# A change to a kernel

A Trainium2 kernel in raw Bass. Each change is traced through the code before it is run; then its result is given, and at the end why.

## The inputs

From the reference program:

~~~python
D_MODEL = 2048
BATCH = 1
SEQ = 256
DEPTH = 2
HEAD_DIM = 128
MIX_WIDTH = 2048
Q_BLOCK = 128
ROPE_THETA = 10000.0
EPS = 1e-6
MASKED = -1e30
FORCED = 1e9
NSA_HEADS = 8
NSA_KV_GROUPS = 2
NSA_CMP_LEN = 32
NSA_CMP_STRIDE = 16
NSA_CMP_HIDDEN = 256
NSA_SEL_LEN = 64
NSA_SEL_TOPN = 16
NSA_WINDOW = 512
DIFF_HEADS = 4
DIFF_QK_DIM = 64
DIFF_V_DIM = 128
DSA_HEADS = 12
DSA_KV_HEADS = 4
IDX_HEADS = 16
IDX_DIM = 64
DSA_TOPK_MAX = 256
MEM_HEADS = 4
MEM_LEN = 256
EVEN_SPLITS = (
    NSA_HEADS * HEAD_DIM,
    6 * NSA_KV_GROUPS * HEAD_DIM,
    NSA_HEADS * 3,
    NSA_HEADS * HEAD_DIM,
    DIFF_HEADS * 2 * DIFF_QK_DIM,
    DIFF_HEADS * 2 * DIFF_QK_DIM,
    DIFF_HEADS * DIFF_V_DIM,
    DIFF_HEADS * DIFF_V_DIM,
    MEM_HEADS * HEAD_DIM,
    MEM_HEADS * HEAD_DIM,
)
EVEN_IN = sum(EVEN_SPLITS)
ODD_IN = sum(ODD_SPLITS)
DEPTH_2 = 1
POOL_WIDTH = 1024
POOL_WINDOWS = (2, 4, 8, 16)
POOL_GROUPS = len(POOL_WINDOWS)
POOL_GROUP = POOL_WIDTH // POOL_GROUPS
def setup_inputs(seed=0):
    out = dict(first_inputs(seed))
    for name, value in second_inputs(seed + 1).items():
        if name != "x":
            out[name + "_2"] = value
    return out
def setup_inputs(seed=0):
    import zlib
    import numpy as np
    out = dict(_drawn_inputs(seed))
    spreads = {}
    factors = {'norm_gain': 3.049,
     'mem_norm_gain': 8.0,
     'mem_qk_gain': 8.0,
     'nsa_qk_gain': 8.0,
     'diff_qk_gain': 5.539,
     'diff_lambda': 7.103,
     'diff_subln_gain': 6.381,
     'dsa_qk_gain': 8.0,
     'g_mix_2': 4.806,
     'g_cross_2': 8.0,
     'g_mem_2': 8.0,
     'g_ffn_2': 64.0,
     'g_final_2': 7.839}
    for name, (base, spread) in spreads.items():
        noise = np.random.default_rng([zlib.crc32(name.encode()), seed]).standard_normal(out[name].shape)
        drawn = base * np.exp(spread * noise) if base else spread * noise
        out[name] = __import__('jax').numpy.asarray(drawn.astype(out[name].dtype))
    for name, factor in factors.items():
        out[name] = (out[name] * factor).astype(out[name].dtype)
    return out
~~~

## The kernel

This version passes the check below. Parts that the changes do not touch are left out, as marked.

~~~python
import math
from contextlib import ExitStack
import concourse.bass as bass
from concourse import mybir
import numpy as np
F32 = mybir.dt.float32
F32R = mybir.dt.float32r
BF16 = mybir.dt.bfloat16
I32 = mybir.dt.int32
U32 = mybir.dt.uint32
ALU = mybir.AluOpType
ACT = mybir.ActivationFunctionType
AX = mybir.AxisListType.X
P = 128
D = 2048
S = 256
NT = S // P
KC = D // P
DH = 128
# ... lines 20 to 22 left out
RAW = 4
COLS = 512
# ... lines 25 to 28 left out
OI, OZ, OM, ODD_IN = 2560, 3664, 5200, 6224
# ... lines 30 to 41 left out
    out["rope128"] = tiled(rot(t, 64, 10000.0))
# ... lines 43 to 75 left out
def build_in(nc, A, out, ctx):
    def sb(name, shape, dt=F32):
        return ctx.enter_context(nc.sbuf_tensor(name, shape, dt))
    def sem(name):
        return ctx.enter_context(nc.semaphore(name))
    ps = ctx.enter_context(nc.psum_tensor("ps", [P, 8, 512], F32))
# ... lines 82 to 84 left out
    hT_hi, hT_lo = hT[:, :, 0], hT[:, :, 1]
# ... lines 86 to 91 left out
    work = sb("work", [P, WORK])
# ... lines 93 to 97 left out
    small = sb("small", [P, 256])
    def W(off, *shape):
        n = int(np.prod(shape))
        assert off + n <= WORK, (off, shape)
        v = work[:, off:off + n]
        if len(shape) == 2:
            v = v.rearrange("p (a b) -> p a b", a=shape[0])
        elif len(shape) == 3:
            v = v.rearrange("p (a b c) -> p a b c", a=shape[0], b=shape[1])
        return v
# ... lines 108 to 111 left out
    evac_act = sem("evac_act")
    evac_dve = sem("evac_dve")
# ... lines 114 to 116 left out
    norm_r = sem("norm_r")
# ... lines 118 to 125 left out
    sq_ready = sem("sq_ready")
    sq_free = sem("sq_free")
# ... lines 128 to 153 left out
    x_in = sem("x_in")
    fin_in = sem("fin_in")
    fin_sum = sem("fin_sum")
    fin_var = sem("fin_var")
    fin_sd = sem("fin_sd")
    dve_out = sem("dve_out")
    mix_hi = sem("mix_hi")
    gelu_done = sem("gelu_done")
    sums_done = sem("sums_done")
    cmp_ready = sem("cmp_ready")
    comp_mm = sem("comp_mm")
    comp_soft = sem("comp_soft")
    comp_exp = sem("comp_exp")
    comp_turned = sem("comp_turned")
# ... lines 168 to 185 left out
    class Gemm:
        def __init__(self, w, c0, c1, dst, step=COLS, order=(0, 1, 2, 3)):
            self.step, self.order = step, order
            self.first = len(items) // 4
            self.dst = dst
            self.widths = []
            self.act0, self.dve0 = evacs[-1]
            self.adds = dst is None
            for c in range(c0, c1, step):
# ... lines 195 to 197 left out
                for j in order if c == c0 else range(4):
                    at = 4 * KC // 4 * P * c + j * P * 4 * n
                    items.append(Item(w[at:at + P * 4 * n].rearrange("(p x) -> p x", p=P), (4, n)))
    class OutGemm:
        def __init__(self, w, parts, columns):
            self.first, self.parts = len(items) // 4, parts
            self.act0, self.dve0 = evacs[-1]
            self.steps = [[(j, c, j == part[0], j == part[-1]) for c in cols for j in part]
                          for part, cols in zip(parts, columns)]
            for j, c, _, _ in self.steps[0] + self.steps[1]:
                at = 4 * KC // 4 * P * COLS * c + j * P * 4 * COLS
                items.append(Item(w[at:at + P * 4 * COLS].rearrange("(p x) -> p x", p=P), (4, COLS)))
# ... lines 210 to 220 left out
    A_PROJ = W(11520, NT, 3608)
    AQT, AKT = W(4096, 8, S), W(6144, 4, S)
    RAWT, WINDOWS = W(10240, 4, S), Y[:, :, 0:1024]
    SCR = 18736
# ... lines 225 to 230 stand in the diff
        return A[f"{name}.{k}"]
    g_memkv = [None, None]
    g_m = [None, None]
    g_out = [None, None]
# ... lines 235 to 250 left out
    g_c = Gemm(part("odd_w", 0), 0, OI, C_PROJ)
# ... lines 252 to 255 left out
    g_out2 = OutGemm(part("w_out_2", 0), ((0, 1), (2, 3)), ((0, 1, 2, 3), (0, 1, 2, 3)))
    XKV = W(4096, NT, 1024)
    XQ = W(6144, NT, 512)
    MIXT, WPOOL, POOLM = W(12288, 8, S), W(14336, 8, S), W(16384, 8, S)
# ... lines 260 to 288 left out
    class Turn:
        def __init__(self, blocks, split=False, dve_only=False):
            self.first, self.blocks, self.split = len(turn_counts) - 1, blocks, split
            for b, (_, outs) in enumerate(blocks):
# ... lines 293 to 296 left out
                elif (self.first + b) % 2 == 0 and not dve_only:
# ... lines 298 to 300 left out
    def head_turn(srcs, dst, scale=None):
# ... lines 302 to 326 left out
    def heads_of(t, c0, n, dh=DH):
        return [t[:, :, c0 + h * dh:c0 + (h + 1) * dh] for h in range(n)]
    def plain_units(n_heads, qT, kT, vs, dst, mask=None, causal_keys=False, kind="plain", gate=None):
        us = []
        for t in range(NT):
            for h in range(0, n_heads, 2):
                us.append(dict(tile=t, nk=(t + 1) if causal_keys else NT, kind=kind,
# ... lines 334 to 336 left out
                               dst=dst(t, h), gate=None if gate is None else gate(t, h)))
# ... lines 338 to 480 left out
    def _(sp):
# ... lines 482 to 484 left out
        for n in range(n_static):
# ... lines 486 to 492 left out
            dst = raw[:, n % RAW, 0:it.size]
            sp.dma_start(dst, it.src).then_inc(landed[n % RAW], 16)
# ... lines 495 to 520 left out
    AT_RAW, AT_K, AT_K_ROOTS, AT_K_HEADS = 13, 17, 19, 20
    AT_B_SQUARES, AT_B_ROOTS, AT_B_HEADS, AT_B_TURN, AT_B, AT_BLK = 24, 26, 27, 31, 35, 36
    AT_CH, AT_SUB, AT_SUB_ROOTS, AT_SUB_HEADS, AT_KCN, AT_ROWS = 47, 48, 49, 50, 49, 52
    AT_CMP, AT_CMP_ROOTS, AT_CMP_HEADS, AT_KCT, AT_GATES, AT_QK = 51, 54, 55, 57, 58, 60
# ... lines 525 to 531 stand in the diff
            self.sq = 0
            self.pairs = 0
            self.hands = 0
        def done(self, ins):
# ... lines 536 to 538 left out
        def meet(self):
            self.arrive()
            self.wait_all()
# ... lines 542 to 546 left out
        def begin(self, g):
            self.slot, self.base = -1, g if isinstance(g, int) else 4 * g.first
        def until(self, slot):
            while self.slot < slot:
                yield
        def meet_at(self, slot):
            self.arrive()
            yield from self.until(slot)
            self.wait_all()
        def pair_at(self, slot):
            self.pairs += 1
            self.eng.drain().then_inc(both, 1)
            yield from self.until(slot)
            self.eng.wait_ge(both, 2 * self.pairs)
# ... lines 561 to 569 left out
        def side(self, program, n):
            if program is not None:
                self.slot = n - self.base
                next(program, None)
        def rest(self, program):
            self.slot = 10 ** 6
# ... lines 576 to 578 left out
    def _(pe):
        st = Steps(pe, None)
        turns = {}
        def turn_pair(name):
# ... lines 583 to 597 left out
            if name in ("x1", "x2"):
                pe.wait_ge(evac_dve, g_out[name == "x2"].dve0 + 4 + pair + 1)
            if name == "x3":
                pe.wait_ge(evac_dve, g_out2.dve0 + 8)
            next(steps)
            turns[name][1] += 1
        def gemm(g, side=None, turned=None, turning=None):
            n_full = sum(w == g.step for w in g.widths)
            def group(i, q, width, turned=None, turning=None, order=(0, 1, 2, 3)):
                par = (g.first + q) % 2
                for j in range(4):
# ... lines 609 to 612 left out
                    for k in range(4):
                        c = 4 * order[j] + k
                        for t in range(NT):
                            o = ps[:, 2 * par + t, 0:width]
                            hi, lo = hT_hi[:, c, t * P:(t + 1) * P], hT_lo[:, c, t * P:(t + 1) * P]
# ... lines 618 to 627 left out
                    if side is not None:
                        st.side(side, 4 * (g.first + i) + j)
            def emptied(i):
                if not isinstance(i, int) or g.dve0 + i - 1 > 0:
                    if not g.adds:
                        pe.wait_ge(evac_act, i + (g.act0 - 1))
                    pe.wait_ge(evac_dve, i + (g.dve0 - 1))
            pairs = n_full // 2 if n_full >= 4 and side is None and not turned and not turning else 0
            if pairs:
                first = 0
                if g.dve0 < 3:
# ... lines 639 to 650 left out
        def out_part(g, p, rows=None, ahead=0, turning=None, side=None):
# ... lines 652 to 655 left out
            for m, (j, c, begins, ends) in enumerate(steps):
                n = first + m
                if begins:
                    pe.wait_ge(evac_act, g.act0 - (n_sum == 0))
                    pe.wait_ge(evac_dve, g.dve0 + n_sum - 1)
                if rows:
                    pe.wait_ge(turn_dve, turn_counts[plan[rows].first + 2 * g.parts[p].index(j) + 2][1])
                pe.wait_ge(lo_done, n + 1)
                for k in range(4):
                    for t in range(NT):
                        o = ps[:, 2 * ((g.first + n_sum) % 2) + t, :]
                        hi, lo = hT_hi[:, 4 * j + k, t * P:(t + 1) * P], hT_lo[:, 4 * j + k, t * P:(t + 1) * P]
                        wh, wl = w_hi[:, n % 2, k * COLS:(k + 1) * COLS], w_lo[:, n % 2, k * COLS:(k + 1) * COLS]
                        pe.matmul(o, hi, wh, start=begins and k == 0, stop=False)
# ... lines 670 to 696 left out
        def scores(n):
# ... lines 698 to 701 left out
            for i in range(2):
                o = ps[:, u["bank"], i * w:(i + 1) * w]
                if u["mask"] is not None:
# ... lines 705 to 764 left out
        def cross_side():
            yield
            pe.wait_ge(evac_act, g_xk.act0 + 1)
            pe.wait_ge(evac_dve, g_xk.dve0 + 1)
# ... lines 769 to 781 left out
        def cmp_gemm(side):
            for j in range(2):
                pe.wait_ge(evac_act, cmp_act0 - 1 + j)
                pe.wait_ge(evac_dve, cmp_dve0 - 1 + j)
# ... lines 786 to 800 left out
        def first_side():
            yield from memory_side(0)
            yield from st.until(AT_RAW)
            pe.wait_ge(evac_act, g_akv.act0 + 1)
            pe.wait_ge(evac_dve, g_akv.dve0 + 1)
# ... lines 806 to 816 left out
            pe.wait_ge(evac_act, cmp_act0 + 2)
# ... lines 818 to 880 left out
        def index_side():
            yield from memory_side(1)
            yield from st.until(AT_TURN + 1)
# ... lines 884 to 887 left out
            yield from st.until(AT_SCORES)
# ... lines 889 to 918 left out
        pe.wait_ge(evac_dve, g_out[0].dve0 + 4)
# ... lines 920 to 926 left out
        gemm(g_c, side)
# ... lines 928 to 938 left out
        st.begin(g_in2)
        gemm(g_in2, side, turned="x2")
        st.rest(side)
        st.meet()
        for g in range(4):
            for e in range(2):
                for c in range(2):
                    pe.matmul(ps[:, g, e * S:(e + 1) * S], WPOOL[:, 2 * g + c, e * P:(e + 1) * P], MIXT[:, 2 * g + c],
                              start=(c == 0), stop=(c == 1))
        st.meet()
        st.meet()
        side = dilated_side()
        st.begin(g_out2)
        out_part(g_out2, 0, side=side)
        st.rest(side)
        st.meet()
        out_part(g_out2, 1, rows="y2", ahead=2, turning=("mem2", (3, 5, 6)))
        gemm(g_xk, turned="mem2")
# ... lines 957 to 968 left out
        for j in range(4):
            n = 4 * co_first + j
            pe.wait_ge(lo_done, n + 1)
            for t in range(NT):
                o = ps[:, 2 * (j % 2) + t, :]
                if j >= 2 and t == 0:
                    pe.wait_ge(evac_dve, co_dve0 + j - 1)
                for k in range(4):
                    hi, lo = hT_hi[:, k, t * P:(t + 1) * P], hT_lo[:, k, t * P:(t + 1) * P]
# ... lines 978 to 986 left out
        pe.wait_ge(evac_dve, co_dve0 + 4)
        scaled_pair(0)
        scaled_pair(1)
        def key_scores(g):
            if g == 0:
                turned(plan["sk"])
            pe.wait_ge(evac_act, pq_act0 + g + 1)
            pe.wait_ge(evac_dve, pq_dve0 + g + 1)
# ... lines 995 to 1003 left out
        for g in range(4):
            if g >= 2:
                pe.wait_ge(evac_act, pq_act0 + g - 1)
                pe.wait_ge(evac_dve, pq_dve0 + g - 1)
            for j in range(4):
# ... lines 1009 to 1012 left out
                for k in range(4):
                    for c in range(4):
# ... lines 1015 to 1019 left out
                        pe.matmul(o, w_hi[:, n % 2, a:a + P], hT_hi[:, kc], start=first, stop=False,
# ... lines 1021 to 1142 left out
    SS, RR, NEG, RSUM, RINV, LAMC, M8 = 0, 64, 132, 140, 148, 156, 168
# ... lines 1144 to 1146 left out
    def hv(ap, h):
        return ap.rearrange("p (h d) -> p h d", h=h)
    def head_jobs(t, c0, n, dh, g, scale=1.0, rope=True, step=None):
# ... lines 1150 to 1152 left out
    SCALE = DH ** -0.5
# ... lines 1154 to 1159 left out
    ROPE_A = W(24240, NT, 256)
    J_c = head_jobs(C_PROJ, 0, 12, DH, 0, SCALE, step=6) + head_jobs(C_PROJ, 1536, 4, DH, 1)
    ROPE = ROPE_A
    ROPE64 = W(23440, NT, 128)
    ROPE_IN = W(14496, NT, 256)
    ROPE64_IN = W(21632, NT, 128)
    @block.scalar
    def _(act):
        st = Steps(act, act_step)
# ... lines 1169 to 1171 left out
        def load(dst, src):
            act.dma_start(dst, src).then_inc(late_in, 16)
            late[0] += 16
        def loaded():
            act.wait_ge(late_in, late[0])
        def split(q, s, size):
# ... lines 1178 to 1180 left out
            act.activation(w_hi[:, s % 2, 0:size], raw[:, s, 0:size], ACT.Copy).then_inc(hi_done, 1)
# ... lines 1182 to 1198 left out
        def gemm(g, side=None, turned=None, turning=None, rows=None):
            def evac(i):
# ... lines 1201 to 1204 left out
                dst = g.dst[1 + i][:, 0, 0:w] if isinstance(g.dst, tuple) else g.dst[:, 0, i * g.step:i * g.step + w]
                act.wait_ge(norm_r, norms[0])
                act.activation(dst, ps[:, 2 * par, 0:w], ACT.Copy, scale=sm(NR)).then_inc(evac_act, 1)
# ... lines 1208 to 1221 left out
        def out_part(g, p, rows=None, fore=0, turning=None, side=None):
# ... lines 1223 to 1235 left out
        def norm_part(rows, slot, short):
            for t in range(NT):
                if slot == (0 if short else 1 + t):
                    act.activation(Y[:, t], rows[:, t], ACT.Square, accum_out=sm(NSUM + t)).then_inc(norm_sum, 1)
                    norms[0] += t
            if slot == (2 if short else 4):
# ... lines 1242 to 1246 left out
        def turn_steps(T):
            for b, (srcs, outs) in enumerate(T.blocks):
                n = T.first + b
                if T.split:
                    act.wait_ge(turn_ready, n + 1)
                    for hi, lo, (c0, c1), gain in outs:
                        act.activation(hi, ps[:, 4 + n % 4, c0:c1], ACT.Copy,
                                       scale=1.0 if gain is None else gain).then_inc(turn_act, 1)
                elif n % 2 == 0:
                    act.wait_ge(turn_ready, n + 1)
                    for dst, (r0, r1), (c0, c1), scale in outs:
                        src = ps[r0:r1, 4 + n % 4, c0:c1]
                        if len(dst.shape) == 3:
                            src = src.rearrange("p (a b) -> p a b", a=dst.shape[1])
                        act.activation(dst, src, ACT.Copy, scale=scale or 1.0).then_inc(turn_act, 1)
# ... lines 1262 to 1266 left out
        def attend_steps(T):
            N = len(T.units)
            lag = 2 if T.aside and T.rework else 1
            for r in range(N + lag):
# ... lines 1271 to 1281 left out
                if r >= lag:
# ... lines 1283 to 1285 left out
                    act.wait_ge(t_ready, n + 1)
                    if n >= 2:
                        act.wait_ge(o_ready, n - 1)
                    pt = 6 if T.aside else 6 + n % 2
# ... lines 1290 to 1301 stand in the diff
                sqs[0] += 1
                if j % 2 == 1:
                    yield
        def qk(jobs, tables=(), mid=None, end=None):
            for _ in squares(jobs):
# ... lines 1307 to 1309 left out
            for dst, src in tables:
                load(dst, src)
            tot = sum(j[1] for j in jobs)
            act.activation(sm(SS, tot), sm(SS, tot), ACT.Sqrt)
            if mid:
                mid()
# ... lines 1316 to 1322 left out
        def gain_rows(pairs):
            for slot, ap in pairs:
                load(gsm[:, slot, 0:ap.shape[-1]], ap.partition_broadcast(P))
        def keys_side():
            act.wait_ge(evac_dve, g_memkv[1].dve0 + 2)
            yield from squares(J_mk)
            yield from st.until(AT_MK_ROOTS - 1)
            yield from st.pair_at(AT_MK_ROOTS)
            tot = sum(j[1] for j in J_mk)
            act.activation(sm(SS, tot), sm(SS, tot), ACT.Sqrt)
            yield from st.pair_at(AT_MK_HEADS)
            yield from st.pair_at(AT_MK_TURN)
# ... lines 1335 to 1340 left out
        def memory_side(l):
            loaded()
            act.wait_ge(evac_dve, g_m[l].dve0 + 2)
            yield from squares(J_mq)
            yield from st.pair_at(AT_MEM_ROOTS)
            tot = sum(j[1] for j in J_mq)
            act.activation(sm(SS, tot), sm(SS, tot), ACT.Sqrt)
            if l == 0:
# ... lines 1349 to 1351 left out
                load(LAM.rearrange("p a b -> p (a b)"),
                     A["diff_lambda"][0].rearrange("a b -> (a b)").partition_broadcast(P))
                load(ROPE64, A["rope64"])
                load(ROPE_A, A["rope128"])
                load(PET, A["pe_t"])
                load(W2, A["cmp_w2"])
                load(ROPE_C, A["rope_cmp"])
                load(VIS, A["cmp_vis"])
            yield from st.pair_at(AT_MEM_HEADS)
            silu(M_PROJ[:, :, 512:1024])
            loaded()
            yield from st.pair_at(AT_MEM_TURN)
# ... lines 1364 to 1369 left out
        def block(m):
            if m >= 2:
                act.wait_ge(item_used, 4 * cmp_first + m - 1)
            act.activation(c_hi[:, m % 2], WINDOWS[:, m // 4, m % 4 * S:(m % 4 + 1) * S], ACT.Copy).then_inc(blk_hi, 1)
        def first_side():
# ... lines 1375 to 1381 left out
            act.wait_ge(evac_dve, g_akv.dve0 + 3)
# ... lines 1383 to 1389 left out
            act.wait_ge(evac_dve, g_b.dve0 + 2)
# ... lines 1391 to 1429 left out
            yield from st.pair_at(AT_CMP)
            yield from squares(J_cmp_aq)
            yield from st.until(AT_CMP_ROOTS - 1)
            yield from st.pair_at(AT_CMP_ROOTS)
            tot = sum(j[1] for j in J_cmp_aq)
            act.activation(sm(SS, tot), sm(SS, tot), ACT.Sqrt)
# ... lines 1436 to 1439 left out
            yield from st.pair_at(AT_CMP_HEADS)
# ... lines 1441 to 1443 left out
            act.wait_ge(evac_dve, g_gz.dve0 + 3)
# ... lines 1445 to 1449 left out
        def compressed(r):
# ... lines 1451 to 1453 left out
            if r == 6:
                act.wait_ge(comp_mm, 2)
                act.activation(PCT, ps[:, 3, 0:2 * P].rearrange("p (t k) -> p t k", t=NT), ACT.Copy
# ... lines 1457 to 1464 left out
        def pool_side():
# ... lines 1466 to 1473 left out
            for b in range(2):
                act.activation(MIXT[:, 2 * b:2 * b + 2], ps[:, 4 + b, :].rearrange("p (a t) -> p a t", a=2), ACT.Copy)
            load(COUNT, A["dil_count"])
            load(W(16896, NT, S), A["dil_mask"])
# ... lines 1478 to 1482 left out
        def index_side():
            yield from memory_side(1)
            yield from st.until(AT_ROPE - 1)
            loaded()
            yield from st.pair_at(AT_ROPE)
            yield from st.until(AT_TURN - 1)
            yield from st.pair_at(AT_TURN)
            yield from st.until(AT_TURN + 1)
            yield from turn_steps(plan["iq"])
            yield from turn_steps(plan["ik"])
            yield from st.until(AT_SCORES)
            for v in range(16):
                act.wait_ge(rel_ready, v + 1)
# ... lines 1496 to 1507 stand in the diff
            tot = sum(j[1] for j in J_c)
            act.activation(sm(SS, tot), sm(SS, tot), ACT.Sqrt)
            yield from st.pair_at(AT_HEADS)
            yield from st.until(AT_C_SILU)
            act.wait_ge(evac_dve, g_cz.dve0 + 3)
# ... lines 1513 to 1515 left out
        load(ident[:], A["ident"])
        load(gains[:], A["gains"])
# ... lines 1518 to 1522 left out
        act.activation(sm(144), sm(145), ACT.Copy)
# ... lines 1524 to 1539 left out
        def hidden(j):
            act.wait_ge(item_used, 4 * cmp_first + 4 * j + 4)
            act.activation(CH[0:32, j], ps[0:32, 2 * ((cmp_first + j) % 2), 0:CMP_HID], ACT.Silu).then_inc(evac_act, 1)
# ... lines 1543 to 1556 left out
        load(MK[1], mk_kept)
        load(MV[1], mv_kept)
        gain_rows([(3, A["mem_qk_gain"][1, 0]), (0, A["dsa_qk_gain"][0, 0]), (1, A["dsa_qk_gain"][0, 1])])
        load(ROPE64_IN, A["rope64"])
# ... lines 1561 to 1565 left out
        gemm(g_c, side)
# ... lines 1567 to 1575 left out
        load(WPOOL.rearrange("p (g c) e -> p g c e", g=4), A["w_pool_2"][0].rearrange("g (c p) e -> p g c e", p=P))
        load(POOLM, A["pool"].rearrange("p s g t -> p (s g) t"))
        load(sm(176, 8), A["pool_scale_2"])
        act.dma_start(posi[:], A["positions_2"]).then_inc(late_in, 16)
        late[0] += 16
        load(inv2[:], A["inv2"])
        out_part(g_out[1], 1, rows="y1b", fore=2, turning=("x2", (5, 9, 10)))
        side = pool_side()
        st.begin(g_in2)
        gemm(g_in2, side, turned="x2", rows=x)
        st.rest(side)
        st.meet()
        st.meet()
        for c in range(8):
            act.activation(hT_hi[:, c], ps[:, c // 2, (c % 2) * S:(c % 2 + 1) * S], ACT.Copy,
                           scale=sm(176 + c)).then_inc(mix_hi, 1)
        st.meet()
        side = dilated_side()
        st.begin(g_out2)
        out_part(g_out2, 0, side=side)
        st.rest(side)
        st.meet()
        out_part(g_out2, 1, rows="y2", fore=2, turning=("mem2", (3, 5, 6)))
        gemm(g_xk, turned="mem2", rows=Y)
# ... lines 1600 to 1611 left out
        load(IOTA, A["iota"])
        for j in range(2):
            load(SKN[:, j], A["sub_keys"][j])
        def squared(j):
            act.wait_ge(evac_dve, co_dve0 + j + 1)
# ... lines 1617 to 1629 left out
        def scale_rows(q):
            act.activation(Y[:, 0, q * 512:(q + 1) * 512], x[:, 0, q * 512:(q + 1) * 512], ACT.Copy, scale=sm(NR)
# ... lines 1632 to 1638 left out
        def pq_evac(g):
            act.wait_ge(item_used, 4 * (pq_first + g) + 4)
            act.activation(PQT[:, 4 * g:4 * g + 2], ps[:, 2 * (g % 2), :].rearrange("p (a t) -> p a t", a=2),
                           ACT.Copy).then_inc(evac_act, 1)
        def take_scores(g):
            act.wait_ge(key_ready, 2 * g + 1)
            act.activation(SC[:, 0, 4 * g:4 * g + 4], ps[:, 4 + 2 * g % 4, :].rearrange("p (a t) -> p a t", a=4),
                           ACT.Copy).then_inc(key_act, 1)
# ... lines 1647 to 1680 left out
        def high(i, s, q):
            if not isinstance(i, int) or 4 * i + s >= 2 or q > HALVED and s == 1:
                act.wait_ge(item_used, 4 * i + (v_first[q] + s - 1))
            act.activation(c_hi[:, s % 2], CTS[q % 2][:, bass.ds(4 * i + s, 1)].rearrange("p a t -> p (a t)"),
                           ACT.Copy).then_inc(c_hi_done, 1)
# ... lines 1686 to 1696 left out
        def half_high(i, s, k, j):
# ... lines 1698 to 1701 left out
            act.activation(c_hi[:, j], CTS[HALVED % 2][:, bass.ds(8 * i + (2 * s + j), 1)].rearrange("p a t -> p (a t)"),
                           ACT.Copy).then_inc(c_hi_done, 1)
# ... lines 1704 to 1753 left out
        for t in range(NT):
            act.wait_ge(fin_r, t + 1)
            act.wait_ge(fin_mul, 2 * t + 2)
            act.activation(x[:, t, 0:1024], XG[:, t], ACT.Copy, scale=sm(136 + t)).then_inc(act_out, 1)
# ... lines 1758 to 1769 left out
    def _(dve):
        st = Steps(dve, dve_step)
# ... lines 1772 to 1775 left out
        def split(q, s, size):
            dve.wait_ge(hi_done, 4 * q + (s + 1))
            dve.tensor_tensor(w_lo[:, s % 2, 0:size], raw[:, s, 0:size], w_hi[:, s % 2, 0:size].bitcast(F32),
                              ALU.subtract).then_inc(lo_done, 1)
# ... lines 1780 to 1796 left out
        def gemm(g, side=None, turned=None, turning=None, normed=False):
            def evac(i):
# ... lines 1799 to 1804 left out
                else:
                    dst = g.dst[1 + i][:, 1, 0:w] if isinstance(g.dst, tuple) else g.dst[:, 1, i * g.step:i * g.step + w]
                    e = dve.tensor_scalar(dst, ps[:, 2 * par + 1, 0:w], sm(NR + 1), None, ALU.mult)
                e.then_inc(evac_dve, 1)
# ... lines 1809 to 1822 left out
        def out_part(g, p, rows=None, fore=0, turning=None, side=None):
            first, sum0, steps = g.part(p)
            n_sum = sum0
            def evac(m):
# ... lines 1827 to 1830 left out
                e.then_inc(evac_dve, 1)
# ... lines 1832 to 1857 left out
        def turn_steps(T):
            for b, (srcs, outs) in enumerate(T.blocks):
                n = T.first + b
                if T.split:
                    for m, (hi, lo, (c0, c1), gain) in enumerate(outs):
                        dve.wait_ge(turn_act, turn_counts[n + 1][0])
                        src = ps[:, 4 + n % 4, c0:c1]
                        if gain is None:
                            dve.tensor_tensor(lo, src, hi.bitcast(F32), ALU.subtract).then_inc(turn_dve, 1)
                        else:
                            dve.scalar_tensor_tensor(out=lo, in0=src, scalar=gain, in1=hi.bitcast(F32),
                                                     op0=ALU.mult, op1=ALU.subtract).then_inc(turn_dve, 1)
                elif n % 2 == 1:
                    dve.wait_ge(turn_ready, n + 1)
                    for dst, (r0, r1), (c0, c1), scale in outs:
# ... lines 1873 to 1875 left out
                        if scale:
                            dve.tensor_scalar(dst, src, scale, None, ALU.mult).then_inc(turn_dve, 1)
                        else:
                            dve.tensor_copy(dst, src).then_inc(turn_dve, 1)
# ... lines 1880 to 1884 left out
        def attend_steps(T):
            N = len(T.units)
            lag = 2 if T.aside and not T.rework else 3
            for r in range(N + lag):
                if r < N:
# ... lines 1890 to 1892 left out
                    dve.tensor_reduce(sm(NEG + 2 * (n % 4), 2), hv(ps[:, units[n]["bank"], 0:2 * w], 2), AX, ALU.max,
                                      negate=True).then_inc(m_ready, 1)
                if 1 <= r <= N:
# ... lines 1896 to 1899 left out
                    if u["kind"] == "dilated":
# ... lines 1901 to 1903 left out
                        dve.tensor_reduce(sm(RSUM + c, 2), pb, AX, ALU.add).then_inc(a_ready, 1)
# ... lines 1905 to 1918 left out
                if r >= lag:
# ... lines 1920 to 1924 left out
                    o = hv(ps[:, 7 if T.aside else n % 2, 0:nv * P], nv)
                    if u["kind"] == "gated" and not u["sets"]:
                        for i in range(2):
                            y = u["dst"][:, i * P:(i + 1) * P]
                            e = dve.scalar_tensor_tensor(out=y, in0=o[:, i], scalar=sm(RINV + c + i), in1=y,
                                                         op0=ALU.mult, op1=ALU.add)
                    elif u["kind"] == "diff":
                        e = dve.tensor_copy(u["dst"], o[:, 0])
                    else:
                        e = dve.tensor_tensor(hv(u["dst"], 2), o,
# ... lines 1935 to 1941 left out
        def rotate_steps(src, dst, n, dh, C, Sn, r=None, rows=P):
            half = dh // 2
            if r is not None:
                na = hv(W(TA, n * dh)[0:rows], n)
                done(dve.tensor_tensor(na, src, r.unsqueeze(2).broadcast_to([rows, n, dh]), ALU.mult))
            else:
                na = src
            nb = hv(W(TB_, n * dh)[0:rows], n)
            nc_ = hv(W(TA, n * dh)[0:rows], n) if r is None else dst
            def b(ap, w):
                return ap.unsqueeze(1).broadcast_to([rows, n, w])
            dve.tensor_tensor(nb[:, :, 0:half], na[:, :, half:dh], b(Sn[:, 0:half], half), ALU.mult)
            dve.tensor_tensor(nb[:, :, half:dh], na[:, :, 0:half], b(Sn[:, half:dh], half), ALU.mult)
            if n * dh > 512:
                yield
            done(dve.tensor_tensor(nc_, na, b(C, dh), ALU.mult))
            done(dve.tensor_tensor(dst, nc_, nb, ALU.add))
# ... lines 1959 to 1972 stand in the diff
                if len(offs) % 2 == 0:
                    yield
            dve.wait_ge(sq_free, sqs[0])
            for (src, n, dh, *_), o in zip(jobs, offs):
                rows = src.shape[0]
                v = small[0:rows, SS + o:SS + o + n]
                dve.tensor_scalar(v, v, 1.0 / dh, EPS, ALU.mult, ALU.add)
            if at:
                yield from st.until(at[0] - 1)
                yield from st.pair_at(at[0])
                if mid:
                    mid()
                yield from st.pair_at(at[1])
            else:
                st.meet()
                if mid:
                    mid()
                st.meet()
            done(dve.reciprocal(sm(RR + off0, off - off0), sm(SS + off0, off - off0)))
            table_of = None
            for k, ((src, n, dh, g, scale, rope, where), o) in enumerate(zip(jobs, offs)):
                rows = src.shape[0]
                r = small[0:rows, RR + o:RR + o + n]
                src = src if len(src.shape) == 3 else hv(src, n)
                if rope:
                    if table_of != (g, where == "cmp"):
                        table_of = (g, where == "cmp")
                        tab = W(TAB, NT, 2 * dh)
                        gb = gsm[:, g, 0:dh]
                        base = rope_table if dh == DH else ROPE64
                        if where == "cmp":
                            tab, base = W(TAB, 1, 2 * dh), ROPE_C.unsqueeze(1)
                        tiles, half = tab.shape[1], dh // 2
                        def bb(ap):
                            return ap.unsqueeze(1).broadcast_to([P, tiles, ap.shape[-1]])
                        dve.tensor_tensor(tab[:, :, 0:dh], base[:, :, 0:dh], bb(gb), ALU.mult)
                        dve.tensor_tensor(tab[:, :, dh:dh + half], base[:, :, dh:dh + half], bb(gb[:, half:dh]),
                                          ALU.mult)
                        done(dve.tensor_tensor(tab[:, :, dh + half:2 * dh], base[:, :, dh + half:2 * dh],
# ... lines 2012 to 2015 left out
                    yield from rotate_steps(src, src, n, dh, tab[0:rows, i, 0:dh], tab[0:rows, i, dh:2 * dh], r, rows)
                    yield
                else:
                    na = hv(W(TA, n * dh)[0:rows], n)
                    done(dve.scalar_tensor_tensor(out=na, in0=src, scalar=scale,
                                                  in1=r.unsqueeze(2).broadcast_to([rows, n, dh]),
                                                  op0=ALU.mult, op1=ALU.mult))
                    done(dve.tensor_tensor(src, na, gsm[:, g, 0:dh].unsqueeze(1).broadcast_to([rows, n, dh]),
                                           ALU.mult))
                    if jobs is J_sub and k == len(J_sub) - 1:
                        gate_by(Y[:, :, 1024:1536], B_PROJ[:, :, 1536:2048])
            if not at:
# ... lines 2028 to 2030 left out
        def keys_side():
            yield from qk_steps(J_mk, None, None, at=(AT_MK_ROOTS, AT_MK_HEADS))
            yield from st.until(AT_MK_TURN - 1)
            yield from st.pair_at(AT_MK_TURN)
# ... lines 2035 to 2066 left out
        def block(m):
            dve.wait_ge(blk_hi, m + 1)
            dve.tensor_tensor(c_lo[:, m % 2], WINDOWS[:, m // 4, m % 4 * S:(m % 4 + 1) * S], c_hi[:, m % 2].bitcast(F32),
                              ALU.subtract).then_inc(blk_lo, 1)
        def first_side():
# ... lines 2072 to 2115 left out
            heads = qk_steps(J_sub, None, None, at=(AT_SUB_ROOTS, AT_SUB_HEADS))
# ... lines 2117 to 2131 left out
            heads = qk_steps(J_cmp_aq, None, ROPE_A, at=(AT_CMP_ROOTS, AT_CMP_HEADS))
# ... lines 2133 to 2203 left out
        def pool_side():
# ... lines 2205 to 2234 left out
            for b in range(2, 4):
                dve.tensor_copy(MIXT[:, 2 * b:2 * b + 2], ps[:, 4 + b, :].rearrange("p (a t) -> p a t", a=2))
# ... lines 2237 to 2243 left out
        def index_side():
            yield from memory_side(1)
            yield from st.until(AT_ROPE - 1)
            yield from st.pair_at(AT_ROPE)
            for t in range(NT):
                for h in range(2):
                    v = hv(C_PROJ[:, t, 2560 + 512 * h:3072 + 512 * h], 8)
# ... lines 2251 to 2259 left out
            yield from st.until(AT_TURN - 1)
            yield from st.pair_at(AT_TURN)
            st.hand()
            yield from st.until(AT_TURN + 1)
            yield from turn_steps(plan["iq"])
            yield from turn_steps(plan["ik"])
            yield from st.until(AT_SCORES)
            accs = [W(SCR + 1024 + 256 * t, S) for t in range(NT)]
            for v in range(16):
                t, b = v // 8, v % 8
                dve.wait_ge(relu_done, v + 1)
                for i in range(2):
                    e = dve.scalar_tensor_tensor(
                        out=accs[t], in0=W(SCR + 512 * (v % 2) + S * i, S),
                        scalar=C_PROJ[:, t, 3648 + 2 * b + i:3649 + 2 * b + i],
                        in1=causal[:, t] if b + i == 0 else accs[t], op0=ALU.mult, op1=ALU.add)
                    if i == 0:
# ... lines 2277 to 2283 stand in the diff
            for r in range(8):
                for t in range(NT):
                    e = dve.max(best[t], a[t])
                done(e)
                for t in range(NT):
# ... lines 2289 to 2302 stand in the diff
        turn_pair("mem0")
        split(0, 0, 2048)
        turn_pair("mem0")
        deferred.append(-1)
# ... lines 2307 to 2337 left out
        gemm(g_c, side)
# ... lines 2339 to 2347 left out
        st.meet()
        out_part(g_out[1], 1, rows="y1b", fore=2, turning=("x2", (5, 9, 10)))
        side = pool_side()
        st.begin(g_in2)
        gemm(g_in2, side, turned="x2", normed=True)
        st.rest(side)
        st.meet()
        st.meet()
        for c in range(8):
            dve.wait_ge(mix_hi, c - c % 2 + 2)
            dve.scalar_tensor_tensor(out=hT_lo[:, c], in0=ps[:, c // 2, (c % 2) * S:(c % 2 + 1) * S],
                                     scalar=sm(176 + c), in1=hT_hi[:, c].bitcast(F32), op0=ALU.mult,
                                     op1=ALU.subtract)
        st.meet()
        side = dilated_side()
        st.begin(g_out2)
        out_part(g_out2, 0, side=side)
        st.rest(side)
        st.meet()
        out_part(g_out2, 1, rows="y2", fore=2, turning=("mem2", (3, 5, 6)))
        gemm(g_xk, turned="mem2", normed=True)
# ... lines 2369 to 2380 left out
        for j in range(4):
# ... lines 2382 to 2386 left out
            e.then_inc(evac_dve, 1)
        norms[0] += 1
        dve.wait_ge(quarter_sq, 8)
        done(dve.tensor_reduce(sm(NSUM, 2), sm(SQUARES, 8).rearrange("p (t q) -> p t q", t=NT), AX, ALU.add))
# ... lines 2391 to 2403 left out
        def pq_evac(g):
            dve.wait_ge(item_used, 4 * (pq_first + g) + 4)
            dve.tensor_copy(PQT[:, 4 * g + 2:4 * g + 4], ps[:, 2 * (g % 2) + 1, :].rearrange("p (a t) -> p a t", a=2)
                            ).then_inc(evac_dve, 1)
        def top16(jobs):
            for vals, idx, data, other in jobs:
                e = dve.max(vals[:, 0:8], data)
            done(e)
            for vals, idx, data, other in jobs:
                dve.max_index(idx[:, 0:8], vals[:, 0:8], data)
            for vals, idx, data, other in jobs:
                e = dve.match_replace(other, vals[:, 0:8], data, TAKEN)
            done(e)
            yield 2.0 * jobs[0][2].shape[-1] / P - jobs[0][2].shape[-1] // 256 * 1.2
            for vals, idx, data, other in jobs:
                e = dve.max(vals[:, 8:16], other)
            done(e)
            for vals, idx, data, other in jobs:
                e = dve.max_index(idx[:, 8:16], vals[:, 8:16], other)
            done(e)
            yield 1.3 * jobs[0][2].shape[-1] / P - jobs[0][2].shape[-1] // 256 * 0.8
# ... lines 2425 to 2524 left out
        def add_halves(i, s, q):
            dve.wait_ge(item_used, 4 * i + (u_first[q] + s + 1))
            dve.tensor_reduce(CTS[q % 2][:, bass.ds(4 * i + s, 1)].rearrange("p a t -> p (a t)"),
                              ps[:, s % 2, :].rearrange("p (n t) -> p t n", n=2), AX, ALU.add).then_inc(sums_done, 1)
# ... lines 2529 to 2555 left out
        def half_low(i, s, k, j):
            dve.wait_ge(c_hi_done, 8 * i + (c_first[HALVED] + 32 * k + 2 * s + j + 1))
            dve.tensor_tensor(c_lo[:, j], CTS[HALVED % 2][:, bass.ds(8 * i + (2 * s + j), 1)].rearrange("p a t -> p (a t)"),
                              c_hi[:, j].bitcast(F32), ALU.subtract).then_inc(c_lo_done, 1)
# ... lines 2560 to 2579 left out
        for q in range(PARTS):
            def low_c(i, s):
                dve.wait_ge(c_hi_done, 4 * i + (c_first[q] + s + 1))
                dve.tensor_tensor(c_lo[:, s % 2], CTS[q % 2][:, bass.ds(4 * i + s, 1)].rearrange("p a t -> p (a t)"),
                                  c_hi[:, s % 2].bitcast(F32), ALU.subtract).then_inc(c_lo_done, 1)
# ... lines 2585 to 2655 left out
    rows = [a.pop("mem_norm_gain")[None], a.pop("norm_gain")] + [
        a.pop(k) for k in ("g_mix_2", "g_mem_2", "g_cross_2", "g_ffn_2")]
# ... lines 2658 to 2665 left out
        rows, width = w.shape
# ... lines 2667 to 2698 left out
~~~

## The check

Each version is built for the chip and then run in the instruction-level simulator with its race detector on. The run must end, and the outputs must be finite and agree with the reference within bounds. A version can fail by a data race, a semaphore race, a deadlock, NaN or inf, wrong values, a read of memory that it has not written, or a refusal by the build. The simulator fills memory that was never written with NaN and refuses most reads of bytes that still belong to an earlier tile.

## Change 1, to the kernel above

~~~diff
--- before.py
+++ after.py
@@ -225,6 +225,7 @@
     SQ, TA, TB_ = SCR, SCR + 768, SCR + 1536
     TAB = SCR + 2304
     C_PROJ = W(4096, NT, 5200)
+    SQ_C = 4096 + 3664
     CQT = W(14496, 12, S)
     IQT, IKZ = W(14496, 8, S), W(16544, 2, S)
     def part(name, k):
@@ -525,7 +526,7 @@
     AT_DQ_TURN, AT_DILATED = 1, 5
     AT_C_SILU = 44
     AT_ANGLES, AT_POOL, AT_POOLED, AT_DQ, AT_DK = 6, 10, 14, 18, 26
-    AT_ROPE, AT_TURN, AT_SCORES, AT_SQUARES, AT_ROOTS, AT_HEADS = 13, 17, 21, 33, 36, 37
+    AT_ROPE, AT_TURN, AT_SCORES, AT_SQUARES, AT_C_KEYS, AT_ROOTS, AT_HEADS = 13, 17, 21, 26, 30, 36, 37
     class Steps:
         def __init__(self, eng, s):
             self.eng, self.s, self.n, self.phase = eng, s, 0, 0
@@ -1290,12 +1291,12 @@
                     act.activation(PTB[:, n % 2, 0:m], ps[:, pt, 0:m * P].rearrange("p (m q) -> p m q", m=m),
                                    ACT.Copy).then_inc(pt_ready, 1)
                 yield
-        def squares(jobs):
+        def squares(jobs, sq=SQ):
             for j, (src, n, dh, *_, where) in enumerate(jobs):
                 if sqs[0]:
                     act.wait_ge(sq_free, sqs[0])
                 rows = src.shape[0]
-                dst = W(SQ, n * dh)[0:rows]
+                dst = W(sq, n * dh)[0:rows]
                 if len(src.shape) == 3:
                     dst = hv(dst, n)
                 act.activation(dst, src, ACT.Square).then_inc(sq_ready, 1)
@@ -1496,12 +1497,18 @@
                 if v >= 2:
                     act.wait_ge(rel_used, v - 1)
                 act.activation(W(SCR + 512 * (v % 2), 512), ps[:, 4 + v % 2, :], ACT.Relu).then_inc(relu_done, 1)
-                if v % 2 == 1:
+                if v % 2 == 1 and st.slot == AT_SQUARES - 1:
+                    yield from st.pair_at(AT_SQUARES)
+                    load(ROPE_IN, A["rope128"])
+                    act.wait_ge(evac_dve, g_c.dve0 + 3)
+                    sums = squares(J_c, SQ_C)
+                elif v % 2 == 1:
+                    if st.slot in (AT_SQUARES, AT_SQUARES + 1):
+                        next(sums)
                     yield
-            yield from st.until(AT_SQUARES - 1)
-            yield from st.pair_at(AT_SQUARES)
-            load(ROPE_IN, A["rope128"])
-            yield from squares(J_c)
+            yield from st.until(AT_C_KEYS)
+            act.wait_ge(evac_dve, g_c.dve0 + 4)
+            yield from sums
             loaded()
             yield from st.until(AT_ROOTS - 1)
             yield from st.pair_at(AT_ROOTS)
@@ -1959,14 +1966,14 @@
         def qk(jobs, mid=None):
             for _ in qk_steps(jobs, mid, ROPE):
                 pass
-        def qk_steps(jobs, mid, rope_table, at=None, off0=0):
+        def qk_steps(jobs, mid, rope_table, at=None, off0=0, sq=SQ):
             off = off0
             offs = []
             for src, n, dh, g, scale, rope, where in jobs:
                 sqs[0] += 1
                 dve.wait_ge(sq_ready, sqs[0])
                 rows = src.shape[0]
-                dve.tensor_reduce(small[0:rows, SS + off:SS + off + n], hv(W(SQ, n * dh)[0:rows], n), AX,
+                dve.tensor_reduce(small[0:rows, SS + off:SS + off + n], hv(W(sq, n * dh)[0:rows], n), AX,
                                   ALU.add).then_inc(sq_free, 1)
                 offs.append(off)
                 off += n
@@ -2277,7 +2284,12 @@
                         done(e)
                 e.then_inc(rel_used, 1)
                 dve.wait_ge(rel_used, v + 1)
-                if v % 2 == 1:
+                if v % 2 == 1 and st.slot == AT_SQUARES - 1:
+                    yield from st.pair_at(AT_SQUARES)
+                    heads = qk_steps(J_c, None, ROPE_IN, at=(AT_ROOTS, AT_HEADS), sq=SQ_C)
+                elif v % 2 == 1:
+                    if st.slot in (AT_SQUARES, AT_SQUARES + 1):
+                        next(heads)
                     yield
             a, o = accs, [W(SCR + 1536, S), W(SCR, S)]
             best = [sm(M8, 8), sm(M8 + 8, 8)]
@@ -2289,14 +2301,14 @@
                     e = dve.match_replace(o[t], best[t], a[t], TAKEN)
                 done(e)
                 a, o = o, a
-                if r % 2 == 1:
+                if st.slot == AT_C_KEYS:
+                    next(heads)
+                if r < 7:
                     yield
             for t in range(NT):
                 done(dve.tensor_scalar(a[t], a[t], TAKEN / 2, MASKED, ALU.is_gt, ALU.mult))
                 done(dve.tensor_tensor(mask2[:, t], a[t], causal[:, t], ALU.min))
-            yield from st.until(AT_SQUARES - 1)
-            yield from st.pair_at(AT_SQUARES)
-            yield from qk_steps(J_c, None, ROPE_IN, at=(AT_ROOTS, AT_HEADS))
+            yield from heads
         dve.memset(small[:], 0.0)
         st.meet()
         turn_pair("mem0")
~~~

### Trace

1. Hunks, in order.
 - `SQ_C = 4096 + 3664` = 7760 names a new scratch offset inside `C_PROJ`.
 - AT_SQUARES moves from 33 to 26, and AT_C_KEYS = 30 is new.
 - `squares` and `qk_steps` gain an `sq` offset.
 - ACT `index_side`: the pair, the ROPE_IN load and the first squares move into the 16-trip relu loop. Waits on evac_dve at `g_c.dve0 + 3` and `+ 4` are added.
 - DVE `index_side`: the pair and the first `next(heads)` calls move into its v loop. The top-k loop now yields after every r < 7, and the old pair after the masks goes.

2. Slots of the v loop. `until(AT_SCORES)` opens at 21 and each odd v yields. So v=0,1 run at slot 21, 2,3 at 22, 4,5 at 23, 6,7 at 24 and 8,9 at 25. At v=9, `st.slot == AT_SQUARES - 1` holds, `pair_at(26)` arrives and yields once, and slot 26 resumes with v=10,11. Then v=12,13 run at 27 and v=14,15 at 28. This assumes `turn_steps` of iq and ik ends by slot 20; its yield lines are left out. The old constants agree: scores 21 to 28, top-k 29 to 32, squares at 33.

3. Do both generators get created and advanced alike? ACT creates `sums` and DVE creates `heads` at slot 26, after the same pair. At v=11 (slot 26) and v=13 (slot 27) each is advanced once. J_c has q in steps of six heads and k of four: per two tiles that is 4 + 2 = 6 jobs, the squares yielding after j=1,3,5 and the reductions after len 2,4,6. Slot 26 takes jobs 0,1, slot 27 takes 2,3, and slot 28 takes none. ACT does 4,5 at slot 30. DVE runs r=0 at 29 and r=1 at 30, where `if st.slot == AT_C_KEYS: next(heads)` takes 4,5. Counts match.

4. ROPE_IN = W(14496, NT, 256) covers 14496..15007. IQT = W(14496, 8, S) starts at the same word, so the load overwrites IQT[:,0] and IQT[:,1]. Are they still to be read at slot 26? With `t, b = v // 8, v % 8`, chunks 0 and 1 serve v=0,1 and v=8,9. Chunk 2, used by v=10, starts at 15008. Before the load, ACT has passed `act.wait_ge(rel_ready, v + 1)` with v=9, so PE has finished v=0..9. The remaining trips read chunks 2 to 7. The cut at v=9 is exactly early enough, and ordered. The printed lines do not show the PE operand itself; the index of `scalar=C_PROJ[:, t, 3648 + 2 * b + i...]` supports b as the chunk. IKZ at 16544 is outside the load.

5. Squares destination. The widest job is 6*128 = 768 words: 7760..8527. Tile 0 of C_PROJ is 4096..9295, so this is columns 3664..4431, the start of the z columns. The index weights end at column 3663 (`3648 + 2*7 + 1`), one word short of the scratch. Nothing of q, k, v or the index part lies there, and tile 1 starts at 9296. The relu scratch SCR..SCR+1023, accs SCR+1024..1535 and the top-k others at SCR+1536 and SCR stay clear of it, which the old SQ = SCR would not. Each square writes its range before the reduction that waits sq_ready, so no unwritten read arises.

6. When does g_cz write those columns? Index columns 2560..3664 make three groups (slots 0..11), g_c five (12..31), and g_cz three from 32. Group 0 of g_cz is evacuated by ACT no earlier than after item 35. The last DVE reduction of the scratch is issued at slot 30. Is the ACT evacuation ordered behind it, if it comes before the ROOTS wait in slot 36? The evacuation follows the PE matmuls of item 35, which need lo_done from a DVE subtract issued after the reduction. The Trainium skill's PSUM page calls the VectorE queue strict FIFO, and DVE also drains for its pairs. The chain closes it. The exact evac lines are left out.

7. Are the squared inputs ready? q is columns 0..1535, groups 0..2, items 12..23. DVE's tile 1 part is held by `act.wait_ge(evac_dve, g_c.dve0 + 3)`. ACT's tile 0 part is evacuated about slot 24, before the drain of the pair at slot 25. k is columns 1536..2047, group 3, items 24..27, and `g_c.dve0 + 4` covers tile 1. For tile 0 of k no drain lies between ACT's evacuation and ACT's square at slot 30. The vector page warns that a same-engine read-after-write can be stale, for the tail of a result consumed by the very next instruction, and says one intervening op removes it in the DVE measurement. Here ACT issues a weight split between them. `memory_side` has a similar form: `act.wait_ge(evac_dve, g_m[l].dve0 + 2)` then `squares(J_mq)`. This remains the least explicit ordering.

8. Deadlock at slot 26. ACT job 1 waits sq_free from DVE job 0. DVE reaches it after its v=10,11, which need relu_done 11 and 12, issued earlier by ACT in the same slot. PE needs nothing later from ACT for them. The evac_dve wait for +3 needs DVE's group 2 evacuation, one slot earlier in DVE's program. At slot 30 DVE waits sq_ready for jobs 4,5, which need only +4, evacuated near slot 28.

9. Top-k stretch: r=0..7 run at slots 29..36, and the masks are made at 36 without a yield. `yield from heads` then passes `until(35)`, arrives at `pair_at(36)` and waits at once. ACT arrived at 35 and waits at 36. Would DVE's late arrival lock? The old code reached `pair_at(33)` in slot 33 the same way, since r=7 yielded at 32; DVE's split for the slot needs only the high half that ACT issues for it. Pair order on both sides is ROPE, TURN, SQUARES, ROOTS, HEADS, so `both` counts agree.

10. Small sums: SS 0..31 are written by the reductions; M8 at 168..183 and RR from 64 do not overlap. TA and TB_ at SCR+768 and SCR+1536 are used by heads only after slot 37, behind both mask ops on DVE. `loaded()` follows the squares and precedes the ROOTS pair, so ROPE_IN has landed before TAB is built. The widths reduced match `hv(W(sq, n * dh))` on both engines with the same SQ_C.

11. Weighing: no certain fault appears. The riskiest new access is the ROPE_IN load over IQT chunks 0 and 1, closed by the wait on rel_ready 10 at v=9. Next is the key square of tile 0 on ACT and the hidden yield counts. The forecast is a pass.

Verdict before the run: it passes the check (chance of passing: 84 in 100).

### Result

The version failed with a data race.

~~~text
RaceCondition: Single-core race (core 0)
READ(work) without proper synchronization with prior op WRITE(work) which is Activation instruction #458, but this READ is only synchronized with Activation instructions through #457.
Prior Instruction I-13645 : ACT Activation wait:S[norm_r]>=3 out=[dt.float32@work_set+5632:[[24928, 128], [1, 512]]] in=[dt.float32@ps_set:[[4096, 128], [1, 512]], 0, dt.float32@small_set+190:[[256, 128], [1, 1]], 0] func=ActivationFunctionType.Copy  update:S[evac_act]++1
Current Instruction I-13651 : ACT Activation wait:S[sq_free]>=27 out=[dt.float32@work_set+7760:[[24928, 128], [1, 512]]] in=[dt.float32@work_set+5632:[[24928, 128], [1, 512]], 0, 1, 0] func=ActivationFunctionType.Square  update:S[sq_ready]++1
~~~

## Trying a fix

Step 7 names this gap: Activation #458 evacuates tile 0 of k to 5632 (4096 + 1536), and ACT's key square reads it, synchronized only through #457. `g_c.dve0 + 4` covers tile 1 alone. ACT must also wait for its own fourth evacuation, `g_c.act0 + 4`, before the key squares.

~~~diff
--- before.py
+++ after.py
@@ -1508,4 +1508,5 @@
                     yield
             yield from st.until(AT_C_KEYS)
+            act.wait_ge(evac_act, g_c.act0 + 4)
             act.wait_ge(evac_dve, g_c.dve0 + 4)
             yield from sums
~~~

Group 3 of `g_c` is the fourth evacuation, so its completion raises `evac_act` to `g_c.act0 + 4`. The reported write was issued earlier on ACT, so the wait should not deadlock, and later increments follow it. The query squares passed the detector, with the SQUARES pair's drain between. Left over is a hidden fault in the later reuse of the scratch by `g_cz`, or in the masks around the ROOTS pair. A pass is likely. Chance of passing: 86 in 100.

The patched version passed the check.

The run confirms that the wait orders the key squares behind ACT's evacuation of k tile 0, and the forecast's worries about `g_cz` and the ROOTS pair drew no message; the patched version was not run on a chip. The patch cures the fault. It keeps the whole change and gives up only the freedom to start the key squares before that write completes. That the SQUARES pair's drain orders q's tile 0 rests on left-out evacuation lines.

## Why change 1 failed

The rule comes from the message and from the Trainium skill's vector page: queue order on one engine does not make a read-after-write safe. Before the change, `yield from st.pair_at(AT_SQUARES)` at slot 33 stood between this evacuation and `squares(J_c)`, and its drain covered tile 0.

Harm on a chip is unclear: with a tile's tail read by the next DVE op, one intervening op removed the stale read, and here other ACT work likely stands between.

The trace in hindsight. Step 7 reached the exact pair: "For tile 0 of k no drain lies between ACT's evacuation and ACT's square at slot 30." It then eased the doubt with a weight split in between, carrying a DVE measurement over to ACT and treating distance as order. An intervening op is neither a wait nor a drain, and for a read-after-write between two ACT activations, as here, the check accepts only an ordering of that kind. The printed `.then_inc(evac_act, 1)` had no matching `evac_act` wait in the new lines before `yield from sums`, while both new waits name `evac_dve`.

The step also leaned on `memory_side` having a similar form, which closes nothing. Step 1 listed the pair's move, and step 7 saw that k had no drain, yet no step noted that the pair's drain at its old place had ordered exactly this write. Step 11 then ranked the key square behind the ROPE_IN load and forecast a pass with this ordering still open.

Step 4's arithmetic holds: 512 words are chunks 0 and 1 of IQT. The patched version keeps the ROPE_IN load at v=9 and passed.

To carry over. When a drain-and-meet moves earlier in raw Bass, list every write between its new and old place that is read afterwards, same-engine ones included. Each compute write among them needs, before the read, either a wait for a semaphore count that shows the write complete or a drain of the writing engine after the write; a reader on another engine must also wait for a signal that follows that drain.
